# A change to a kernel

A Trainium2 kernel in raw Bass. Each change is traced through the code before it is run; then its result is given, and at the end why.

## The inputs

From the reference program:

~~~python
D_MODEL = 1024
BATCH = 1
SEQ = 2048
DEPTH = 1
DEC_BATCH = 8
DEC_SEQ = 1
PAST_LEN = 16384
PAGE_SIZE = 128
ML_HEADS = 4
ML_DK = D_MODEL // 8
ML_DV = D_MODEL // 8
ML_WIDTH = ML_HEADS * ML_DV
ML_QK_WIDTH = ML_HEADS * ML_DK
ML_CHUNK = 128
CM_HEADS = 4
CM_HEAD_DIM = D_MODEL // 8
CM_WIDTH = CM_HEADS * CM_HEAD_DIM
CM_CHUNK = 128
MIX_WIDTH = ML_WIDTH + CM_WIDTH
IN_SIZES = (ML_QK_WIDTH, ML_QK_WIDTH, ML_WIDTH, ML_WIDTH, ML_HEADS, ML_HEADS, CM_WIDTH, CM_WIDTH)
N_IN = sum(IN_SIZES)
D_FF = -(-8 * D_MODEL // (3 * 256)) * 256
N_MOD = 6
EPS = 1e-6
kernel_name = "hybrid_mlstm_chunkmlp_decode_step"
_drawn_inputs = setup_inputs
def setup_inputs(seed: int = 0) -> dict:
    key = jax.random.key(seed)
    ks = jax.random.split(key, 24)
    f = jnp.float32
    nrm = lambda k_, s: jax.random.normal(k_, s, f)
    inp = {}
    inp['x_prompt'] = nrm(ks[0], (BATCH, SEQ, D_MODEL))
    inp['x_sample'] = nrm(ks[1], (DEC_BATCH, DEC_SEQ, D_MODEL))
    inp['c_prompt'] = nrm(ks[2], (BATCH, D_MODEL))
    inp['c_sample'] = nrm(ks[3], (DEC_BATCH, D_MODEL))
    inp['state_mlstm_C'] = 0.5 * nrm(ks[4], (DEPTH, DEC_BATCH, ML_HEADS, ML_DV, ML_DK))
    inp['state_mlstm_n'] = 0.5 * nrm(ks[5], (DEPTH, DEC_BATCH, ML_HEADS, ML_DK))
    inp['state_mlstm_m'] = nrm(ks[6], (DEPTH, DEC_BATCH, ML_HEADS))
    inp['w_ada'] = nrm(ks[7], (DEPTH, D_MODEL, N_MOD * D_MODEL)) * D_MODEL ** -0.5
    inp['b_ada'] = 0.02 * nrm(ks[8], (DEPTH, N_MOD * D_MODEL))
    inp['g_norm1'] = 1.0 + 0.05 * nrm(ks[9], (DEPTH, D_MODEL))
    inp['w_in'] = nrm(ks[10], (DEPTH, D_MODEL, N_IN)) * D_MODEL ** -0.5
    f_bias = jnp.broadcast_to(jnp.linspace(3.0, 6.0, ML_HEADS, dtype=f), (DEPTH, ML_HEADS))
    i_bias = 0.1 * nrm(ks[11], (DEPTH, ML_HEADS))
    inp['b_gate'] = jnp.concatenate([i_bias, f_bias + 0.05 * nrm(ks[12], (DEPTH, ML_HEADS))], axis=-1)
    inp['g_mlstm_head'] = 1.0 + 0.05 * nrm(ks[13], (DEPTH, ML_HEADS, ML_DV))
    inp['ln_v_g'] = 1.0 + 0.05 * nrm(ks[14], (DEPTH, CM_HEADS, CM_HEAD_DIM))
    inp['ln_v_b'] = 0.02 * nrm(ks[15], (DEPTH, CM_HEADS, CM_HEAD_DIM))
    inp['w_s'] = nrm(ks[16], (DEPTH, CM_HEADS, CM_CHUNK, CM_CHUNK)) * CM_CHUNK ** -0.5
    inp['b_s'] = 1.0 + 0.1 * nrm(ks[17], (DEPTH, CM_HEADS, CM_CHUNK))
    inp['w_out'] = nrm(ks[18], (DEPTH, MIX_WIDTH, D_MODEL)) * MIX_WIDTH ** -0.5
    inp['g_norm2'] = 1.0 + 0.05 * nrm(ks[19], (DEPTH, D_MODEL))
    inp['w_gate_up'] = nrm(ks[20], (DEPTH, D_MODEL, 2 * D_FF)) * D_MODEL ** -0.5
    inp['w_down'] = nrm(ks[21], (DEPTH, D_FF, D_MODEL)) * D_FF ** -0.5
    inp['g_final'] = 1.0 + 0.05 * nrm(ks[22], (D_MODEL,))
    return inp
def setup_inputs(seed=0):
    import zlib
    import numpy as np
    out = dict(_drawn_inputs(seed))
    spreads = {}
    factors = {'g_mlstm_head': 4.37, 'ln_v_b': 2.856}
    for name, (base, spread) in spreads.items():
        noise = np.random.default_rng([zlib.crc32(name.encode()), seed]).standard_normal(out[name].shape)
        drawn = base * np.exp(spread * noise) if base else spread * noise
        out[name] = __import__('jax').numpy.asarray(drawn.astype(out[name].dtype))
    for name, factor in factors.items():
        out[name] = (out[name] * factor).astype(out[name].dtype)
    return out
~~~

## The kernel

This version passes the check below. Parts that the changes do not touch are left out, as marked.

~~~python
from contextlib import ExitStack
import concourse.bass as bass
from concourse import mybir
F32 = mybir.dt.float32
F32R = mybir.dt.float32r
BF16 = mybir.dt.bfloat16
ALU = mybir.AluOpType
ACT = mybir.ActivationFunctionType
AX = mybir.AxisListType
P = 128
D = 1024
KT = D // P
SEQ = 2048
BLK = 512
NBLK = SEQ // BLK
TT = BLK // P
H = 4
PN = P + 1
GRP = 32
HW = H * P
NB = 8
R = NB + 1
NMOD = 6
DFF = 2816
FT = DFF // P
N_IN = 6 * HW + 2 * H
Q0, K0, V0, O0, GATE0 = 0, HW, 2 * HW, 3 * HW, 4 * HW
# ... lines 28 to 30 left out
QSCALE = float(P) ** -0.5
MASKED = -1.0e30
IN_COLS = [c0 + P * i for c0 in (V0, K0, Q0, S0, O0, U0) for i in range(H)]
N_WIN = len(IN_COLS)
# ... lines 35 to 37 left out
S_DOWN = S_UP + 2 * FT
# ... lines 39 to 52 left out
THIN_AT = tuple(2 + 10 * g // 3 for g in range(FT // 2))
PART0 = ((0, BLK), (0, BLK), (BLK, D), (BLK, D))
# ... lines 55 to 61 stand in the diff
           9: ("C4", "C5"), 10: ("C6", "C7"), 11: ("ST",), 13: ("SN",)}
VECTOR_SAMPLES = {2: ("SG", "SV"), 3: ("SW",), 4: ("SD",), 7: ("C0", "C1"), 8: ("C2",), 9: ("C3", "C4"),
                  10: ("C5", "C6"), 11: ("ST",), "A0": ("C7", "SQ"), 13: ("SN",), "A2": ("SX",)}
QK_LOADS = {4: (0,), 5: (1,), 7: (2,), 11: (3,)}
N_ADA = NMOD * D // BLK
N_ADA0 = 4
# ... lines 68 to 74 stand in the diff
    def __init__(self, sem, per=0, before=0):
        self.sem, self.per, self.before = sem, per, before
    def at(self, blk, n):
        return blk * self.per + (self.before + n)
def hybrid_step(nc, x_prompt, x_sample, c_prompt, c_sample, state_C, state_n, state_m, w_ada, b_ada,
# ... lines 80 to 83 left out
    with ctx:
# ... lines 85 to 97 left out
        hT_hi, HT = new("hT_hi", [P, KT, BLK], F32R)
        hT_lo, HL = new("hT_lo", [P, KT, BLK], F32R)
# ... lines 100 to 106 left out
        raw, _ = new("raw", [P, 2, KT, P], F32)
# ... lines 108 to 111 left out
        qT = place("qT", [P, H, BLK], F32, U)
        kT = place("kT", [P, H, BLK], F32, U + 8 * kb)
        vT = place("vT", [P, H, BLK], F32, U + 16 * kb)
        v_tm = place("v_tm", [P, TT, H, PN], F32, U + 24 * kb)
        V = U + 32 * kb + 512
# ... lines 117 to 134 left out
        both = lambda ap: ap.rearrange("p (a b) -> p a b", b=HB)
# ... lines 136 to 143 left out
        R1 = place("R1", [P, BLK], F32, X1 + 12 * kb + 128)
        CN, _ = new("CN", [P, H, PN], F32)
# ... lines 146 to 151 left out
        wT, _ = new("wT", [P, H, P], F32)
        bias_cm, _ = new("bias_cm", [P, H, P], F32)
        g_fin, _ = new("g_fin", [P, D], F32)
        mask, _ = new("mask", [P, P], F32)
        ident, _ = new("ident", [P, P], F32)
        gw, _ = new("gw", [P, P + (KT - 1) * H], F32R)
        modT, _ = new("modT", [P, NMOD * KT], F32)
# ... lines 159 to 162 left out
        onecol, _ = new("onecol", [P, 1], F32)
# ... lines 164 to 173 left out
        WD, _ = new("WD", [P, TT, H], F32)
        dd, _ = new("dd", [P, 4, H], F32)
        SS, _ = new("SS", [P, TT, H], F32)
# ... lines 177 to 179 left out
        MV, _ = new("MV", [P, TT, H, 2], F32)
# ... lines 181 to 207 left out
        mod0 = place("mod0", [R, N_ADA0 * BLK], F32, X1 + 4 * kb)
# ... lines 209 to 224 left out
        w_raw = place("w_raw", [P, H, P], F32, X1 + 12 * kb)
        gw_raw = place("gw_raw", [P, 2, KT, H], F32, HL + 14 * kb)
        lnb_lh = place("lnb_lh", [2, H, P], F32, X1)
        cmb_rh = place("cmb_rh", [2, H, P], F32, X1 + 2 * kb)
# ... lines 229 to 245 left out
        wd_scratch = nc.dram_tensor("wd_scratch", [7, P, QM, BLK], F32).ap()
        banks = ctx.enter_context(nc.psum_tensor("banks", [P, 8, 512], F32))
        bank = [banks[:, i, :] for i in range(8)]
        G = bank[0:2]
        T = bank[2:4]
        SP_, EP_, N1, N2 = bank[4:8]
        def two_banks(first, step):
            return banks[:, first:first + step + 1:step, 0:2 * PN].rearrange("p b (h e) -> p b h e", e=PN)
        PV, QC, KV = two_banks(4, 2), two_banks(5, 2), two_banks(2, 1)
        s_gu = N1[:, 0:FT * 2 * NB].rearrange("p (i u b) -> p i u b", u=2, b=NB)
        VST_BANK = [T[0], T[1], N1, N2]
# ... lines 257 to 263 stand in the diff
        SEVEN_BANK = {P1: T, P2: T, P5: G, P6: (N1, N2), P7: T, P3: G, P4: T}
        sems = {}
        def sem(name):
            if name not in sems:
                sems[name] = ctx.enter_context(nc.semaphore(name))
            return sems[name]
# ... lines 270 to 289 left out
        def signal(name, per, before=0):
            return Signal(sem(name), per, before)
        down_rows_in = [sem(f"down_rows_in{i}") for i in range(3)]
        raw_in = [signal(f"raw_in{i}", 16 * (S_DOWN // 2 + 1)) for i in range(2)]
# ... lines 294 to 302 left out
        part_lo = signal("part_lo", 15)
# ... lines 304 to 310 stand in the diff
        act_ready = signal("act_ready", FT)
# ... lines 312 to 325 left out
        h32 = signal("h32", 2 * KT, KT)
        h_ready = signal("h_ready", 2 * KT, KT + 2)
# ... lines 328 to 330 left out
        gates_ps = signal("gates_ps", 1)
# ... lines 332 to 338 left out
        col_ps = signal("col_ps", 1)
# ... lines 340 to 346 stand in the diff
        a_done = signal("a_done", TT)
# ... lines 348 to 392 left out
        in_v = w_in[0].rearrange("(k p) n -> p k n", p=P)
        out_v = w_out[0].rearrange("(k p) n -> p k n", p=P)
        def pairs(t, slot):
            return t[:, slot].rearrange("p k n -> p (k n)").rearrange("p (k n) -> p k n", n=BLK)
# ... lines 397 to 403 left out
        thin_ev = signal("thin_ev", 0, 2)
        def thin_stage(t, n=BLK):
            st = stage[:, t] if t < N_ADA0 else (ada_stage if t < N_ADA else in_stage)[t % 2]
            return st[:, 0:KT * n].rearrange("p (k n) -> p k n", k=KT)
# ... lines 408 to 414 stand in the diff
            return qk_in[b // 2 % 3].sem, 64 * (1 + b // 6)
        def mod_rows(t):
            return mod0[:, t * BLK:(t + 1) * BLK] if t < N_ADA0 else mod_ring[:, t % 4]
        @block.sync
        def _(sp):
            sp.dma_start(xs[0:NB, :], c_sample).then_inc(sem("c_in"), 16)
            sp.dma_start(xs[NB:R, :], c_prompt).then_inc(sem("cp_in"), 16)
            sp.dma_start(mod0[:, :], b_ada[:, 0:N_ADA0 * BLK].broadcast_to([R, N_ADA0 * BLK]))\
# ... lines 423 to 435 stand in the diff
                if n < 2:
                    sp.wait_ge(lo_done.sem, lo_done.at(blk, S_DOWN + n - 1))
                    done = raw_in[n]
# ... lines 439 to 442 left out
                src = wd_scratch[(0, 2, 1, 5, 4, 3, 6)[prod], :, m0:m1, :]
                sp.dma_start(sev_flat(dst, m1 - m0).rearrange("p (k n) -> p k n", n=BLK), src).then_inc(done.sem, 16)
            def load_pair(blk, s, view, q, j):
                sp.wait_ge(lo_done.sem, lo_done.at(blk, s - 1))
                sp.dma_start(pairs(raw, s % 2), view[:, 2 * q:2 * q + 2, j * BLK:(j + 1) * BLK])\
                    .then_inc(raw_in[s % 2].sem, 16)
            def gate_row(done, dst, n, c0, c1):
                sp.dma_start(dst, gate_rows[n:n + 1, c0:c1].broadcast_to([P, c1 - c0])).then_inc(done.sem, 16)
            load_in(None, 0)
            load_in(None, 1)
            def sample_loads(s):
                if s == 3:
                    sp.wait_ge(sem("proj_out"), 16 * N_TH_IN)
                    for dst, src in ((proj[:, 0:GATE0], proj_rows[:, 0:GATE0]), (proj[:, GATE0:], proj_rows[:, U0:]),
                                     (sm["pg"][:, :], proj_rows[:, GATE0:U0])):
                        sp.dma_start(dst, src).then_inc(sem("proj_in"), 16)
# ... lines 459 to 477 left out
            def window_loads(blk, last=False):
                for s in range(2, N_WIN):
# ... lines 480 to 482 left out
                    if s == MAX_ROWS_AT:
                        sp.wait_ge(row_m.sem, row_m.at(blk, 1))
                        sp.dma_start(max_rows, R1[0:H, :]).then_inc(max_out.sem, 16)
# ... lines 486 to 490 left out
            def sp_block(blk):
# ... lines 492 to 499 left out
                with sp.Fori(0, FT) as i:
                    for u in range(2):
                        sp.wait_ge(lo_done.sem, lo_done.at(blk, S_UP + u - 1) + i * 2)
                        sp.dma_start(raw[:, u, :, :], up_v[:, :, bass.ds(i * P + u * DFF, P)])\
                            .then_inc(raw_in[u].sem, 16)
                for n in range(NSEV):
# ... lines 506 to 508 left out
                        sp.wait_ge(sem("wd_out"), 48 * SEVEN_K[n - len(SEVEN_K)][1])
# ... lines 510 to 517 stand in the diff
                    if s >= S_OUT + 2:
                        sp.wait_ge(sem("s_read"), s - 1 - S_OUT)
                def load_pair(s, view, q, j):
                    slot_free(s)
                    sp.dma_start(pairs(raw, s % 2), view[:, 2 * q:2 * q + 2, j * BLK:(j + 1) * BLK])\
                        .then_inc(raw_in[s % 2].sem, 16)
# ... lines 524 to 531 left out
                for n in range(2 * FT):
                    i, u = divmod(n, 2)
                    slot_free(S_UP + n)
                    sp.dma_start(raw[:, u, :, :], up_v[:, :, i * P + u * DFF:(i + 1) * P + u * DFF])\
                        .then_inc(raw_in[u].sem, 16)
# ... lines 537 to 550 left out
        def _(pool):
# ... lines 552 to 623 left out
            def down_sums():
# ... lines 625 to 628 left out
                def load(m):
                    pool.dma_start(wd_tmp[:, 1 - m % 2].rearrange("p (t j) n -> p t (j n)", t=2), pairs_v[m])\
                        .then_inc(wd_in[m % 2], 16)
# ... lines 632 to 737 left out
        def _(act):
# ... lines 739 to 760 left out
            act.wait_ge(sem("small_ps"), 1)
# ... lines 762 to 837 left out
            def first_product_out(blk):
                act.wait_ge(gated.sem, gated.at(blk, FT))
                for i in range(2):
                    if i == 0:
                        act.wait_ge(prod_ps.sem, prod_ps.at(blk, 1))
                    else:
                        act.wait_ge(slab_used.sem, slab_used.at(blk, sev_end(P1)))
                    act.activation(work[:, 2 + i], SEVEN_BANK[P1][i], ACT.Copy).then_inc(u_set.sem, 1)
            def high_part(blk, prod, i):
                m0, m1 = PIECES[i]
                if prod != P4:
                    first = {P5: 0, P7: 3, P6: 6, P3: 9}[prod] + i + 1
                    act.wait_ge(quad_sum.sem, quad_sum.at(blk, first if isinstance(blk, int) else 4 * QM))
                act.wait_ge(slab_used.sem, slab_used.at(blk, sev_end(prod - 2)))
                act.activation(part[:, m0:m1, 2 * (prod % 2), :], piece_source(blk, prod, m0, m1), ACT.Copy)\
                    .then_inc(part_hi.sem, 1)
            def scale_right(blk, rows):
                act.wait_ge(rs.sem, rs.at(blk, MEANS[1]))
                for i in rows:
                    act.activation(xn[:, KT // 2:KT, i, :],
                                   x_sb[:, i, BLK:D].rearrange("p (k e) -> p k e", e=P), ACT.Copy,
                                   scale=rrt[:, i:i + 1]).then_inc(right_scaled.sem, 1)
            def norm_tile(blk, n, k, a_col, b_col):
                act.wait_ge(trx.sem, trx.at(blk, n * KT + k + 1))
                act.wait_ge(h_ready.sem, h_ready.at(blk, n * KT + k - 1))
                ps = UP_NORM_BANK[k] if n == 0 else NT_BANK[k % 2] if n == 1 else FIRST_NORM_BANK[k]
                out = next_tmp[k % 2] if n == 1 else work[:, 2 + k % 2]
# ... lines 865 to 872 stand in the diff
                    act.wait_ge(e_done.sem, e_done.at(blk, h + 1))
                act.wait_ge(slab_used.sem, slab_used.at(blk, s + 1))
                act.activation(dst[:, h, :], G[s % 2][:, :], f, scale=scale).then_inc(evac.sem, 1)
# ... lines 876 to 893 left out
            def chunk_a(blk, c):
# ... lines 895 to 897 left out
                act.activation(k_tm[:, :, :], T[0][:, :], ACT.Copy).then_inc(ktm_done.sem, 1)
# ... lines 899 to 905 left out
            def act_block(blk, last, first=False):
                for step in PRE + MIX:
                    if isinstance(step, int):
                        if first and step == N_WIN // 2:
                            act.wait_ge(sem("gates_out"), 64)
                            act.wait_ge(sem("modT_ps"), 1 + N_ADA - N_ADA0)
                        if last and step == 12:
                            act.wait_ge(sem("C_upd"), NB)
                        if not (last and step == 8):
# ... lines 915 to 921 stand in the diff
                        if first and step == 8:
                            fetch("gf_in", g_fin[:, :], g_final.rearrange("(o d) -> o d", o=1).broadcast_to([P, D]))
                        if first and step + N_ADA0 + 1 in range(N_ADA0 + 2, N_ADA):
                            load_ada(step + N_ADA0 + 1)
                        if last and step in (0, 2):
                            load_states(step // 2)
# ... lines 928 to 948 stand in the diff
                        chunk_a(blk, int(step[1]))
# ... lines 950 to 960 left out
                def gate_pairs(pair_i):
                    for u in range(2):
                        act.wait_ge(slab_used.sem, slab_used.at(blk, S_UP + 1 + 2 * u) + pair_i * 4)
                        act.wait_ge(gated.sem, gated.at(blk, u) + pair_i * 2)
                        act.activation(work[:, 2], G[0][:, :], ACT.Sigmoid).then_inc(evac.sem, 1)
                        if last and u == 1:
                            act.wait_ge(sem("s_read"), pair_i * 4 + (N_OUT + 4))
                            act.activation(s_ev[:, :], SP_[:, :], ACT.Copy).then_inc(sem("s_evict"), 1)
# ... lines 969 to 972 left out
                        act.activation(part[:, bass.ds(pair_i, 1), 2 * u, :], quad[:, bass.ds(pair_i, 1), u, :],
                                       ACT.Copy).then_inc(act_hi_done.sem, 1)
# ... lines 975 to 1062 left out
            act.wait_ge(sem("small_set"), 3)
# ... lines 1064 to 1076 left out
        def _(ve):
# ... lines 1078 to 1080 left out
            def link(ins):
                at["n"] += 1
                ins.then_inc(chain.sem, 1)
                if at["blk"] is None:
                    ve.wait_ge(chain.sem, at["n"])
                else:
                    ve.wait_ge(chain.sem, chain.at(at["blk"], at["n"]))
# ... lines 1088 to 1101 left out
            ve.wait_ge(sem("small_ps"), 1)
            ve.tensor_copy(hTs[:, :, :], T[0][:, 0:KT * R]).then_inc(sem("small_set"), 1)
# ... lines 1104 to 1144 left out
            def add_groups(m, t, rows, n):
# ... lines 1146 to 1148 left out
                ve.sem_inc(thin_ev.sem, 1)
# ... lines 1150 to 1162 left out
            def turned(ps, m0, m1):
# ... lines 1164 to 1170 stand in the diff
            def middle_columns():
                ve.wait_ge(sem("modT_ps"), 7)
                ps = turned(SP_, 2, 5)
# ... lines 1174 to 1187 left out
            ve.wait_ge(sem("small_ps"), 2)
            link(ve.tensor_copy(prmT[:, :], T[0][:, 0:NPR]))
            mean_square(0, -1)
            ve.tensor_tensor(dg[:, :, :], ident[:, :].unsqueeze(1).broadcast_to([P, TT, P]),
                             each_head(rrt[:, :]), ALU.mult).then_inc(sem("small_set"), 1)
# ... lines 1193 to 1195 left out
            link(ve.tensor_copy(gw[:, 0:P // 2], raw_gates))
            ve.tensor_tensor(gw[:, P // 2:P], raw_gates, gw[:, 0:P // 2].bitcast(F32), ALU.subtract)
# ... lines 1198 to 1210 stand in the diff
            g = sm["g"]
# ... lines 1212 to 1408 left out
            def spatial(blk):
                for h in range(H):
                    ve.wait_ge(cms.sem, cms.at(blk, h + 1))
                    out = vsT[:, h, :].rearrange("p (c t) -> p c t", c=TT)
                    ve.scalar_tensor_tensor(out=out, in0=heads(CMS_BANK[h]),
                                            scalar=prmT[:, PR_LNG + h:PR_LNG + h + 1],
# ... lines 1415 to 1421 stand in the diff
                link(ve.tensor_tensor(work[:, 0], vsT[:, h, :], uT[:, h, :], ALU.mult))
# ... lines 1423 to 1433 left out
            def tile_ready(blk, phase, j, i, end):
                if i < TT - 1:
                    ve.wait_ge(tile_ps.sem, tile_ps.at(blk, (2 * phase + j) * (TT - 1) + i + 1))
                else:
                    ve.wait_ge(slab_used.sem, slab_used.at(blk, end))
# ... lines 1439 to 1453 left out
            def split_lo_seven(blk, n):
                (m0, m1), (src, hi, lo) = sev_product(n)[1], sev_slot(n)
                ve.wait_ge(hi_done.sem, hi_done.at(blk, S_DOWN + n + 1))
                src, hi, lo = (sev_flat(t, m1 - m0) for t in (src, hi, lo))
# ... lines 1458 to 1582 left out
            def ve_block(blk, last, first=False):
                at["blk"], at["n"] = blk, 0
                for step in PRE + MIX:
                    if isinstance(step, int):
                        if step + 2 <= N_WIN and not (last and step == SCANS_AT):
                            split_lo(blk, step + 2)
# ... lines 1589 to 1603 stand in the diff
                            if step == 10:
# ... lines 1605 to 1639 left out
                if last:
                    ve.tensor_copy(s_ev[:, :], N2[:, :]).then_inc(sem("s_evict"), 1)
# ... lines 1642 to 1659 left out
                def gate_tile(i, m=None, kappa=0, begins=False):
# ... lines 1661 to 1667 stand in the diff
                        for j in range(4):
                            down_sum(m, j)
                    ve.wait_ge(slab_used.sem, slab_used.at(blk, S_UP + 2) + i * 2)
                    ve.wait_ge(silu_done.sem, silu_done.at(blk, 1) + i)
                    out = quad[:, bass.ds(m, 1), kappa::2, :].rearrange("p o t e -> p (o t) e")
                    ve.tensor_tensor(out, both(work[:, 2]), both(G[1][:, :]), ALU.mult).then_inc(gated.sem, 1)
# ... lines 1674 to 1770 left out
        def _(pe):
            mm = pe.matmul
# ... lines 1773 to 1776 left out
            ins.then_inc(sem("small_ps"), 1)
            pe.wait_ge(sem("small_set"), 1)
            def thin(t, lhs, rows, n):
                pe.wait_ge(thin_ev.sem, thin_ev.at(0, t - 1))
# ... lines 1781 to 1787 left out
            pe.sem_inc(thin_ev.sem, 2)
            pe.sem_inc(h_ready.sem, 2)
# ... lines 1790 to 1792 left out
            pe.transpose(T[0][:, 0:NPR], prm[:, :], ident[0:NPR, 0:NPR]).then_inc(sem("small_ps"), 1)
            def spatial_constants(step):
                if step == 0:
# ... lines 1796 to 1815 stand in the diff
                        ins = mm(FIRST_NORM_BANK[k][:, i * P:(i + 1) * P], x_sb[:, i, k * P:(k + 1) * P],
                                 dg[:, i, :], start=True, stop=True)
                    ins.then_inc(trx.sem, 1)
            def turn_rows(out, rows, js):
                for n, j in enumerate(js):
                    ins = pe.transpose(out[:, j * R:(j + 1) * R], rows[:, n * P:(n + 1) * P], ident[0:R, 0:R])
# ... lines 1822 to 1833 stand in the diff
            def row_columns(row_ready, done):
                pe.wait_ge(sem("xs_in"), 16)
                pe.wait_ge(sem("small_set"), 3)
# ... lines 1837 to 1840 left out
                for k in range(KT):
                    ins = pe.transpose(T[1][:, k * NB:(k + 1) * NB], hrow[:, k * P:(k + 1) * P],
                                       ident[0:NB, 0:NB])
# ... lines 1844 to 1861 stand in the diff
            def for_samples(step):
# ... lines 1863 to 1884 left out
            pe.sem_inc(slab_used.sem, 1)
            def product(out, slot, rhs_hi, rhs_lo, tiles, start=True, stop=True, before_tile=None):
                for n, (k, r) in enumerate(tiles):
                    if before_tile is not None:
                        before_tile(k)
                    last = n == len(tiles) - 1
                    mm(out, w_lo[:, slot, k, :], rhs_hi[:, r, :], start=start and n == 0, stop=False)
                    mm(out, w_hi[:, slot, k, :], rhs_lo[:, r, :], start=False, stop=False)
                    ins = mm(out, w_hi[:, slot, k, :], rhs_hi[:, r, :], start=False, stop=stop and last)
                return ins
# ... lines 1895 to 1937 left out
            def tile_product(out, slot, x_hi, x_lo, k0, i, start, stop, before_k=None):
                lo, hi = pairs(w_lo, slot), pairs(w_hi, slot)
                t = slice(i * P, (i + 1) * P)
                for k in range(2):
                    if before_k is not None:
                        before_k(k0 + k)
                    mm(out, x_hi[:, k0 + k, t], lo[:, k, :], start=start and k == 0, stop=False)
                    mm(out, x_lo[:, k0 + k, t], hi[:, k, :], start=False, stop=False)
                    ins = mm(out, x_hi[:, k0 + k, t], hi[:, k, :], start=False, stop=stop and k == 1)
                return ins
# ... lines 1948 to 1988 left out
            def slab_ready(blk, s, j=0):
                pe.wait_ge(lo_done.sem, lo_done.at(blk, s + 1) + j)
# ... lines 1991 to 2007 left out
            def norm_out(blk, ks):
                for k in ks:
                    if k >= 2:
                        pe.wait_ge(h32.sem, h32.at(blk, KT + k - 1))
                    for i in range(TT):
                        if k % 4 == 0:
                            half_scaled = left_scaled if k == 0 else right_scaled
# ... lines 2015 to 2033 stand in the diff
                    w = slice(H * k, H * k + P)
                    pe.wait_ge(h_ready.sem, h_ready.at(blk, k + 1 - KT))
                    mm(EP_[:, :], gw[:, w], hT_lo[:, k, :], start=k == 0, stop=False)
                    ins = mm(EP_[:, :], gw[:, w], hT_hi[:, k, :], start=False, stop=k == KT - 1)
                ins.then_inc(gates_ps.sem, 1)
# ... lines 2039 to 2043 left out
            def decays(blk):
                pe.wait_ge(col_done.sem, col_done.at(blk, 1))
                pe.wait_ge(vtm_done.sem, vtm_done.at(blk, TT))
                mm(T[1][:, 0:TT * H], last_row[:, :], col[:, :, 32:32 + H], start=True, stop=True)\
                    .then_inc(wd_ps.sem, 1)
            def by_tokens(done, src, c, out):
                for h in range(H):
# ... lines 2051 to 2066 stand in the diff
                    pe.wait_ge(num_done.sem, num_done.at(blk, c))
                if c == 3:
# ... lines 2069 to 2075 stand in the diff
            def chunk_b(blk, c):
                t = slice(c * P, (c + 1) * P)
# ... lines 2078 to 2104 left out
            def finish_heads(blk):
                pe.wait_ge(hm_done.sem, hm_done.at(blk, TT))
                pe.wait_ge(ct_done.sem, ct_done.at(blk, TT))
                pe.wait_ge(cms_read.sem, cms_read.at(blk, 2))
                for h in range(H):
# ... lines 2110 to 2120 stand in the diff
            pe.sem_inc(gated.sem, 1)
            pe.sem_inc(silu_done.sem, 1)
            pe.sem_inc(ct_done.sem, 1)
# ... lines 2124 to 2150 stand in the diff
                        if n == 0:
                            pe.wait_ge(cms_read.sem, cms_read.at(blk, H))
                            pe.wait_ge(sem("s_ready"), 1)
                        if n % 2 == 0:
                            for r in (q, q + 1):
                                raw_ready(blk, S_OUT + n + r - q)
                                sample_pairs(N2, r % 2, s_mixp, 2 * r, j, r == 0, r == OUT_Q - 1)
                    slab_ready(blk, S_OUT + n)
# ... lines 2159 to 2165 stand in the diff
                                pe.wait_ge(done.sem, done.at(blk, k % H + 1))
# ... lines 2167 to 2174 left out
                    ins.then_inc(slab_used.sem, 1)
                up_norm(blk, last)
                if last:
                    pe.wait_ge(h32.sem, h32.at(blk, UP_NORM_BANK.index(EP_) + 1))
                    sample_turn(EP_, 1)
                def up_four(half_i, begin):
                    for pair in range(2):
                        slabs, n = half_i * 4, half_i * 2
                        for u in range(2):
                            c = 2 * pair + u
                            sample_at = -1 if not last or u == 1 else 1 if begin and c == 0 else 0
                            def samples():
                                for r in (c, c + 1):
                                    raw_ready(blk, S_UP + r, half_i * 32)
                                    sample_columns(SP_[:, r * P:(r + 1) * P], r % 2, s_hp)
                            if sample_at == 0:
# ... lines 2191 to 2197 stand in the diff
                                        sample_sum(EP_[:, KT * NB:])
                                    pe.wait_ge(h_ready.sem, h_ready.at(blk, k + 1))
                                product(G[0][:, :], 0, hT_hi, hT_lo, every, before_tile=ready)\
                                    .then_inc(slab_used.sem, 1)
                            else:
                                pe.wait_ge(gated.sem, gated.at(blk, pair) + n)
                                product(G[1][:, :], 1, hT_hi, hT_lo, every).then_inc(slab_used.sem, 1)
# ... lines 2205 to 2256 left out
~~~

## The check

Each version is built for the chip and then run in the instruction-level simulator with its race detector on. The run must end, and the outputs must be finite and agree with the reference within bounds. A version can fail by a data race, a semaphore race, a deadlock, NaN or inf, wrong values, a read of memory that it has not written, or a refusal by the build. The simulator fills memory that was never written with NaN and refuses most reads of bytes that still belong to an earlier tile. The race detector takes semaphore waits and drains, with what follows from them, as order. Queue order serves between TensorE's matmuls and transposes, except in the row-tile case below; on another engine it does not order a compute instruction's write after an earlier compute instruction's read, whatever the distance. It also counts as data races, when nothing orders them, two engines on one PSUM bank and 32-partition quadrant, reads included; two matmuls from different row tiles of one tiling mode into one bank and quadrant; and two Pool instructions in which different Q7 cores both read or both write the same 16 partitions, the cores being counted from each operand's start partition. A wait on an engine's compute instruction covers its earlier compute instructions. Most reads of SBUF or PSUM bytes last written under another tensor's name are refused, padding included.

## Change 1, to the kernel above

~~~diff
--- before.py
+++ after.py
@@ -55,7 +55,7 @@
 PART1 = ((BLK, D), (BLK, D), (0, BLK), (0, BLK))
 SUMS_AT = {1: 0, 2: 1, 3: 2, 4: 3, 5: 4, 6: 5, 7: 6, 8: 7, 9: 8, 10: 9, 11: 10, 12: 11}
 MAX_ROWS_AT = 9
-PRE = [0, 1, 2, 3, "R1", 4, "V0", "R2", 5, "V1", "R3", 6, "V2", 7, "R4", "V3", 8, 9, "COL", 10, "WD", 11]
+PRE = [0, 1, 2, 3, "R1", 4, "R2", 5, "R3", 6, 7, "R4", 8, 9, "COL", 10, "WD", 11]
 MIX = ["A0", 12, "B0", 13, "A1", 14, "B1", 15, "A2", "GV", 16, "B2", 17, "VST", 18, "A3", 19, "SO", "B3",
        20, "CMS", "CU0", 21, "CU1", "ML", 22, "CU2", 23, "CU3"]
 SAMPLES = {2: ("SG", "SV"), 3: ("SW",), 4: ("SD",), 6: ("SC",), 7: ("C0", "C1"), 8: ("C2", "C3"),
@@ -68,7 +68,7 @@
 SCANS_AT = 6
 TH_IN = N_ADA
 N_TH_IN = 7
-TURN_AT = range(2, 2 + N_ADA - N_ADA0)
+TURN_AT = range(3, 3 + N_ADA - N_ADA0)
 PR_G1, PR_G2, PR_HEAD, PR_LNG, PR_GF = 0, 8, 16, 20, 24
 NPR = 32
 class Signal:
@@ -257,7 +257,8 @@
         ML_BANK = [T[0], T[1], SP_, EP_]
         CMS_BANK = [SP_, EP_, N1, N2]
         NT_BANK = [SP_, EP_, N1, N2]
-        FIRST_NORM_BANK = [EP_, G[0], SP_, N1, N2, T[0], G[1], T[1]]
+        V_BANK = [G[0], G[1], T[0], T[1]]
+        FIRST_NORM_BANK = V_BANK + [SP_, N1, N2, EP_]
         UP_NORM_BANK = [G[0], SP_, EP_, N1, N2, T[0], T[1], G[1]]
         OUT_BANK = [G[0], T[0], T[1], G[1]]
         DOWN_BANK = [T[0], T[1], G[0], G[1]]
@@ -304,7 +305,7 @@
         hi_done = signal("hi_done", NSLAB)
         lo_done = signal("lo_done", NSLAB)
         slab_used = signal("slab_used", NSLAB, 1)
-        evac = signal("evac", N_WIN + FT, 1)
+        evac = signal("evac", N_WIN - H + FT, 1)
         silu_done = signal("silu_done", FT, 1)
         gated = signal("gated", FT, 1)
         act_hi_done = signal("act_hi_done", FT)
@@ -340,7 +341,7 @@
         col_done = signal("col_done", 1)
         wd_ps = signal("wd_ps", 1)
         wd_done = signal("wd_done", 1)
-        vtr = signal("vtr", TT)
+        vtr = signal("vtr", TT - 1)
         vtm_done = signal("vtm_done", TT)
         ktr = signal("ktr", TT)
         row_e = signal("row_e", 1)
@@ -408,7 +409,7 @@
         def thin_landed(t):
             return 16 * (1 + t // 4 + min(t // 4, N_ADA // 4 - 1))
         def thin_bank(t):
-            return (G if t < N_ADA0 else (N1, N2) if t < N_ADA else T)[t % 2]
+            return ((N1, N2) if t < N_ADA else T)[t % 2]
         def thin_rows(t):
             return proj_gates[0:NB, :] if t == TH_IN + N_TH_IN - 1 else proj_row
         def qk_ready(b):
@@ -423,13 +424,16 @@
                 .then_inc(sem("bada_in"), 16)
             for t in range(N_ADA0):
                 sp.dma_start(thin_stage(t), ada_v[:, :, t * BLK:(t + 1) * BLK]).then_inc(thin_in[t].sem, 16)
-            def load(blk, s, src, nk):
+            def fetch_in(s):
+                if s < H:
+                    sp.dma_start(pairs(raw, s % 2), in_v[:, 2 * s:2 * s + 2, V0:V0 + BLK]).then_inc(raw_in[s % 2].sem, 16)
+                else:
+                    c = IN_COLS[s]
+                    sp.dma_start(raw[:, s % 2, :, :], in_v[:, :, c:c + P]).then_inc(raw_in[s % 2].sem, 16)
+            def load_in(blk, s):
                 if blk is not None:
                     sp.wait_ge(lo_done.sem, lo_done.at(blk, s - 1))
-                sp.dma_start(raw[:, s % 2, 0:nk, :], src).then_inc(raw_in[s % 2].sem, 16)
-            def load_in(blk, s):
-                c = IN_COLS[s]
-                load(blk, s, in_v[:, :, c:c + P], KT)
+                fetch_in(s)
             def load_seven(blk, n):
                 prod, (m0, m1), _, _ = sev_product(n)
                 dst = sev_slot(n)[0]
@@ -510,8 +514,7 @@
                     load_seven(blk, n)
                 for s in range(2):
                     sp.wait_ge(lo_done.sem, lo_done.at(blk, NSLAB - 2 + s))
-                    c = IN_COLS[s]
-                    sp.dma_start(raw[:, s, :, :], in_v[:, :, c:c + P]).then_inc(raw_in[s].sem, 16)
+                    fetch_in(s)
             def sp_last(blk):
                 def slot_free(s):
                     sp.wait_ge(lo_done.sem, lo_done.at(blk, s - 1))
@@ -865,8 +868,19 @@
                 act.activation(out, both(ps[:, :]) if n == 1 else ps[:, :], ACT.Identity,
                                scale=a_col[:, k:k + 1], bias=b_col[:, k:k + 1]).then_inc(h32.sem, 1)
             def mix_slab(blk, s):
+                if s < H - 1:
+                    return
+                if s == H - 1:
+                    for i in range(TT):
+                        if i < TT - 1:
+                            act.wait_ge(vtr.sem, vtr.at(blk, i + 1))
+                        else:
+                            act.wait_ge(slab_used.sem, slab_used.at(blk, H))
+                        act.activation(v_tm[:, i, :, 0:P], V_BANK[i][:, :].rearrange("p (h e) -> p h e", h=H),
+                                       ACT.Copy).then_inc(vtm_done.sem, 1)
+                    return
                 h = s % H
-                dst, f, scale = [(vT, ACT.Copy, 1.0), (kT, ACT.Copy, 1.0), (qT, ACT.Copy, QSCALE),
+                dst, f, scale = [None, (kT, ACT.Copy, 1.0), (qT, ACT.Copy, QSCALE),
                                  (vsT, ACT.Copy, 1.0), (sigT, ACT.Copy, 1.0),
                                  (uT, ACT.Gelu_apprx_tanh, 1.0)][s // H]
                 if dst is sigT:
@@ -915,7 +929,8 @@
                             mix_slab(blk, step)
                             if step + 2 <= N_WIN:
                                 split_hi(blk, step + 2)
-                        if first and step == 0:
+                        if first and step == 1:
+                            act.wait_ge(h_ready.sem, h_ready.at(0, 0))
                             act.wait_ge(sem("xs_in"), 16)
                             act.activation(tmp0[:, :], xs[0:NB, :], ACT.Square, accum_out=sm["sums"][:, :])\
                                 .then_inc(sem("ss1s"), 1)
@@ -928,21 +943,16 @@
                         for piece in SAMPLES.get(step, ()) if last else ():
                             for_samples(piece)
                     elif step == "GV":
-                        act.wait_ge(evac.sem, evac.at(blk, 4 * H))
+                        act.wait_ge(evac.sem, evac.at(blk, 3 * H))
                         act.activation(vsT[:, :, :], vsT[:, :, :], ACT.Gelu_apprx_tanh)\
                             .then_inc(gv_done.sem, 1)
                     elif step == "SO":
-                        act.wait_ge(evac.sem, evac.at(blk, 5 * H))
+                        act.wait_ge(evac.sem, evac.at(blk, 4 * H))
                         act.activation(sigT[:, :, :], sigT[:, :, :], ACT.Sigmoid).then_inc(so_done.sem, 1)
                     elif step == "R2":
                         gate_log(blk)
                     elif step == "R4":
                         gate_weights(blk, last)
-                    elif step[:-1] == "V":
-                        c = int(step[1])
-                        act.wait_ge(vtr.sem, vtr.at(blk, c + 1))
-                        act.activation(v_tm[:, c, :, 0:P], T[c % 2].rearrange("p (h e) -> p h e", h=H),
-                                       ACT.Copy).then_inc(vtm_done.sem, 1)
                     elif step[:-1] == "A":
                         if last and step == "A0":
                             act.wait_ge(sem("C_upd"), 6)
@@ -1164,7 +1174,7 @@
                 return ps[:, m0 * KT * R:m1 * KT * R].rearrange("p (m k r) -> p m k r", r=R, k=KT)
             def first_columns():
                 ve.wait_ge(sem("modT_ps"), 1)
-                link(ve.tensor_copy(modT[:, 0:2 * KT].rearrange("p (m k) -> p m k", k=KT), turned(T[1], 0, 2)[:, :, :, NB]))
+                link(ve.tensor_copy(modT[:, 0:2 * KT].rearrange("p (m k) -> p m k", k=KT), turned(EP_, 0, 2)[:, :, :, NB]))
                 ve.scalar_tensor_tensor(out=A1[:, :], in0=modT[:, KT:2 * KT], scalar=1.0,
                                         in1=prmT[:, PR_G1:PR_G1 + KT], op0=ALU.add, op1=ALU.mult)\
                     .then_inc(sem("small_set"), 1)
@@ -1198,13 +1208,13 @@
             def spatial_constants(step):
                 if step == 0:
                     ve.wait_ge(sem("small_ps"), 3)
-                    ve.tensor_copy(wT[:, :, :], T[0][:, :]).then_inc(sem("small_set"), 1)
+                    ve.tensor_copy(wT[:, :, :], N2[:, :]).then_inc(sem("small_set"), 1)
                 elif step == 1:
                     ve.wait_ge(sem("small_ps"), 4)
-                    ve.tensor_copy(cmb_rh[0:1, :, :], T[0][0:1, :]).then_inc(sem("small_set"), 1)
+                    ve.tensor_copy(cmb_rh[0:1, :, :], SP_[0:1, :]).then_inc(sem("small_set"), 1)
                 elif step == 2:
                     ve.wait_ge(sem("small_ps"), 5)
-                    ve.tensor_copy(bias_cm[:, :, :], T[0][:, :]).then_inc(sem("small_set"), 1)
+                    ve.tensor_copy(bias_cm[:, :, :], N2[:, :]).then_inc(sem("small_set"), 1)
             q8, k8, v8 = (proj[:, c:c + HW] for c in (Q0, K0, V0))
             by_head = lambda a: a.rearrange("b (h e) -> b h e", h=H)
             wi8, wg8, s8, rd8 = (sm["quant"][:, 4 * i:4 * i + 4] for i in (1, 2, 0, 3))
@@ -1415,7 +1425,7 @@
                                             in1=bias_cm[:, h, :].unsqueeze(1).broadcast_to([P, TT, P]),
                                             op0=ALU.mult, op1=ALU.add).then_inc(cms_read.sem, 1)
             def gate_u(blk, h):
-                ve.wait_ge(evac.sem, evac.at(blk, 5 * H + h + 1))
+                ve.wait_ge(evac.sem, evac.at(blk, 4 * H + h + 1))
                 ve.wait_ge(cms_read.sem, cms_read.at(blk, h + 1))
                 if h > 0:
                     ve.wait_ge(cu_ready.sem, cu_ready.at(blk, h))
@@ -1589,15 +1599,15 @@
                         if step == 0 and not first:
                             final_scale(range(TT // 2, TT)).then_inc(y_done.sem, 1)
                         if first:
-                            spatial_constants(step)
+                            spatial_constants(step - 1)
                             if step == 3:
                                 ve.wait_ge(sem("gb_in"), 32)
-                            if step == 2:
+                            if step == 3:
                                 link(sample_norm("ss1s", "ms1s", "r1s", g1b[:, :]))
                                 modulate(0, 1, "h1s")
                             if N_ADA0 <= step + 3 < N_ADA:
                                 modulation(step + 3)
-                            if step == 4:
+                            if step == 5:
                                 sample_columns("h1T_ps", "h1T_set")
                             if step == 8:
                                 middle_columns()
@@ -1661,7 +1671,7 @@
                     split_lo(blk, S_UP + 1, j=i * 2)
                     if not begins:
                         tile_low(i + -1, m if kappa else m + -1, 1 - kappa)
-                    ve.wait_ge(evac.sem, evac.at(blk, N_WIN + 1) + i)
+                    ve.wait_ge(evac.sem, evac.at(blk, N_WIN - H + 1) + i)
                     ve.tensor_tensor(work[:, 2], work[:, 2], G[0][:, :], ALU.mult).then_inc(silu_done.sem, 1)
                     split_lo(blk, S_UP + 2, j=i * 2)
                     if first and kappa == 1:
@@ -1796,20 +1806,19 @@
                     pe.wait_ge(sem("ws_masked"), 1)
                     pe.wait_ge(h32.sem, h32.at(0, 0))
                     for h in range(H):
-                        ins = pe.transpose(T[0][:, h * P:(h + 1) * P], w_raw[:, h, :], ident[:, :])
+                        ins = pe.transpose(N2[:, h * P:(h + 1) * P], w_raw[:, h, :], ident[:, :])
                     ins.then_inc(sem("small_ps"), 1)
                 elif step == 1:
                     pe.wait_ge(sem("small_set"), 4)
-                    mm(T[0][0:1, :], onecol[:, :], wT[:, :, :].rearrange("s h t -> s (h t)"), start=True, stop=True)\
+                    mm(SP_[0:1, :], onecol[:, :], wT[:, :, :].rearrange("s h t -> s (h t)"), start=True, stop=True)\
                         .then_inc(sem("small_ps"), 1)
                 elif step == 2:
                     pe.wait_ge(sem("small_set"), 5)
                     pe.wait_ge(sem("cmb_in"), 32)
+                    pe.wait_ge(thin_ev.sem, thin_ev.at(0, N_ADA0 + 2))
                     for h in range(H):
-                        ins = mm(T[0][:, h * P:(h + 1) * P], lnb_lh[:, h, :], cmb_rh[:, h, :], start=True, stop=True)
+                        ins = mm(N2[:, h * P:(h + 1) * P], lnb_lh[:, h, :], cmb_rh[:, h, :], start=True, stop=True)
                     ins.then_inc(sem("small_ps"), 1)
-                elif step == 3:
-                    pe.wait_ge(sem("small_set"), 6)
             def first_norm(ks):
                 for k in ks:
                     for i in range(TT):
@@ -1822,12 +1831,11 @@
                 ins.then_inc(sem("modT_ps"), 1)
             thin(2, hTs, R, BLK)
             pe.wait_ge(sem("small_set"), 2)
-            first_norm((0, 2))
+            first_norm((0, 1))
             thin(3, hTs, R, BLK)
-            pe.wait_ge(thin_ev.sem, thin_ev.at(0, N_ADA0 - 1))
-            first_norm((1, 3))
+            first_norm((2, 3))
             pe.wait_ge(thin_ev.sem, thin_ev.at(0, N_ADA0))
-            turn_rows(T[1], mod0, range(2 * KT))
+            turn_rows(EP_, mod0, range(2 * KT))
             first_norm(range(4, KT - 1))
             pe.wait_ge(sem("small_set"), 3)
             first_norm((KT - 1,))
@@ -1844,18 +1852,23 @@
                 ins.then_inc(sem(done), 1)
             def modulation(step):
                 t = step + 3
+                if t in (N_ADA0 + 1, N_ADA0 + 3):
+                    pe.wait_ge(sem("small_set"), 4 if t == N_ADA0 + 1 else 6)
                 if N_ADA0 <= t < N_ADA:
                     thin(t, hTs, R, BLK)
                 if step in TURN_AT:
-                    t = step + 2
+                    t = step + 1
+                    if t == N_ADA0:
+                        pe.wait_ge(sem("small_set"), 5)
                     pe.wait_ge(thin_ev.sem, thin_ev.at(0, t + 1))
                     if t == 10:
                         pe.wait_ge(row_n.sem, row_n.at(0, 1))
                     turn_rows(SP_ if t < 10 else EP_, mod_rows(t), range(4 * t, 4 * t + 4))
-                spatial_constants(step)
-                if step == 3:
+                spatial_constants(step - 1)
+                if step == 4:
+                    pe.wait_ge(vtm_done.sem, vtm_done.at(0, TT))
                     row_columns("h1s", "h1T_ps")
-                if step == 5:
+                if step == 6:
                     pe.wait_ge(sem("h1T_set"), 1)
                 if step in (9, 11):
                     pe.wait_ge(sem("mod_read"), 1 if step == 9 else 2)
@@ -2015,19 +2028,6 @@
                             pe.wait_ge(half_scaled.sem, half_scaled.at(blk, i + 1))
                         ins = pe.transpose(NT_BANK[k % 2][:, i * P:(i + 1) * P], xn[:, k, i, :], ident[:, :])
                     ins.then_inc(trx.sem, 1)
-            def first_products():
-                slab_ready(0, 0)
-                for k in range(KT):
-                    w = slice(H * k, H * k + P)
-                    if k == 0:
-                        pe.wait_ge(h32.sem, h32.at(0, FIRST_NORM_BANK.index(G[0]) + 1 - KT))
-                    pe.wait_ge(h_ready.sem, h_ready.at(0, k + 1 - KT))
-                    mm(EP_[:, :], gw[:, w], hT_lo[:, k, :], start=k == 0, stop=False)
-                    ins = mm(EP_[:, :], gw[:, w], hT_hi[:, k, :], start=False, stop=k == KT - 1)
-                    if k == KT - 1:
-                        ins.then_inc(gates_ps.sem, 1)
-                    ins = product(G[0][:, :], 0, hT_hi, hT_lo, [(k, k)], start=k == 0, stop=k == KT - 1)
-                ins.then_inc(slab_used.sem, 1)
             def gates(blk):
                 pe.wait_ge(h32.sem, h32.at(blk, 0))
                 for k in range(KT):
@@ -2051,16 +2051,10 @@
                     ins = pe.transpose(out[:, h * P:(h + 1) * P], src[:, h, c * P:(c + 1) * P],
                                        ident[:, :])
                 ins.then_inc(done.sem, 1)
-            def v_tokens(blk, c):
-                if c == 0:
-                    pe.wait_ge(evac.sem, evac.at(blk, H))
-                if c >= 2:
-                    pe.wait_ge(vtm_done.sem, vtm_done.at(blk, c - 1))
-                by_tokens(vtr, vT, c, T[c % 2])
             def chunk_a(blk, c):
                 t = slice(c * P, (c + 1) * P)
                 if c == 0:
-                    pe.wait_ge(evac.sem, evac.at(blk, 2 * H))
+                    pe.wait_ge(evac.sem, evac.at(blk, H))
                     pe.wait_ge(wd_done.sem, wd_done.at(blk, 1))
                 else:
                     pe.wait_ge(ct_done.sem, ct_done.at(blk, c))
@@ -2069,7 +2063,7 @@
                     pe.wait_ge(vstm_done.sem, vstm_done.at(blk, 1))
                 by_tokens(ktr, kT, c, T[0])
                 if c == 0:
-                    pe.wait_ge(evac.sem, evac.at(blk, 3 * H))
+                    pe.wait_ge(evac.sem, evac.at(blk, 2 * H))
                 for h in range(H):
                     ins = mm(SP_[:, h * P:(h + 1) * P], kT[:, h, t], qT[:, h, t], start=True, stop=True)
                 ins.then_inc(a_done.sem, 1)
@@ -2110,11 +2104,30 @@
                     for c in range(TT):
                         ins = pe.transpose(ML_BANK[h][:, c * P:(c + 1) * P], hm[:, c, h, :], ident[:, :])
                     ins.then_inc(hmtr.sem, 1)
-            def mix_slab(blk, s):
+            def v_slab(blk, s, first):
                 slab_ready(blk, s)
                 if s == 0:
                     pe.wait_ge(sev_read.sem, sev_read.at(blk, 0))
-                pe.wait_ge(evac.sem, evac.at(blk, max(s - 1, 0)))
+                    pe.wait_ge(evac.sem, evac.at(blk, 0))
+                for i in range(TT):
+                    if first and s == 0:
+                        pe.wait_ge(h32.sem, h32.at(0, i + 1 - KT))
+                    def ready(k):
+                        pe.wait_ge(h_ready.sem, h_ready.at(0, k + 1 - KT))
+                    ins = tile_product(V_BANK[i][:, :], s % 2, hT_hi, hT_lo, 2 * s, i, s == 0, s == H - 1,
+                                       before_k=ready if first and i == 0 else None)
+                    if s == H - 1 and i < TT - 1:
+                        ins.then_inc(vtr.sem, 1)
+                ins.then_inc(slab_used.sem, 1)
+            def mix_slab(blk, s, first):
+                if s < H:
+                    v_slab(blk, s, first)
+                    return
+                slab_ready(blk, s)
+                if s < H + 2:
+                    pe.wait_ge(vtm_done.sem, vtm_done.at(blk, s - H + 1))
+                else:
+                    pe.wait_ge(evac.sem, evac.at(blk, s - 1 - H))
                 product(G[s % 2][:, :], s % 2, hT_hi, hT_lo, every).then_inc(slab_used.sem, 1)
             pe.sem_inc(out_read.sem, 1)
             pe.sem_inc(evac.sem, 1)
@@ -2124,27 +2137,24 @@
             handlers = {"R1": gates, "COL": columns, "WD": decays, "VST": vs_tokens, "CMS": spatial,
                         "ML": finish_heads}
             def pe_block(blk, last, first=False):
-                if first:
-                    first_products()
-                else:
+                if not first:
                     gates(blk)
                 for step in PRE + MIX:
                     if isinstance(step, int):
-                        if not (first and step == 0):
-                            mix_slab(blk, step)
+                        mix_slab(blk, step, first)
+                        if first and step == 1:
+                            gates(blk)
                         if first:
                             modulation(step)
                         for piece in SAMPLES.get(step, ()) if last else ():
                             for_samples(piece)
                     elif step in ("COL", "WD", "VST", "CMS", "ML"):
                         handlers[step](blk)
-                    elif step[0] == "V":
-                        v_tokens(blk, int(step[1]))
                     elif step[0] == "A":
                         chunk_a(blk, int(step[1]))
                     elif step[0] == "B":
                         chunk_b(blk, int(step[1]))
-                pe.wait_ge(evac.sem, evac.at(blk, N_WIN - 1))
+                pe.wait_ge(evac.sem, evac.at(blk, N_WIN - 1 - H))
                 for n in range(N_OUT):
                     j, q = divmod(n, OUT_Q)
                     if last:
@@ -2159,7 +2169,7 @@
                     for i in range(TT):
                         ready = None
                         if n == 0 and i == TT - 1:
-                            pe.wait_ge(evac.sem, evac.at(blk, N_WIN))
+                            pe.wait_ge(evac.sem, evac.at(blk, N_WIN - H))
                         if n < OUT_Q and i == 0:
                             def ready(k):
                                 done = mix_ready if k < H else cu_ready
@@ -2191,7 +2201,7 @@
                                 samples()
                             slab_ready(blk, S_UP + c, slabs)
                             if u == 0:
-                                pe.wait_ge(evac.sem, evac.at(blk, N_WIN + pair) + n)
+                                pe.wait_ge(evac.sem, evac.at(blk, N_WIN - H + pair) + n)
                                 pe.wait_ge(silu_done.sem, silu_done.at(blk, pair) + n)
                                 def ready(k):
                                     if last and begin and pair == 0 and k == KT - 2:
~~~

### Trace

1. Hunks in order.
- PRE: the four "V" steps go.
- TURN_AT: range(2,10) becomes range(3,11).
- Banks: V_BANK = G0, G1, T0, T1; FIRST_NORM_BANK becomes G0, G1, T0, T1, SP_, N1, N2, EP_.
- Signals: evac per block 24+22 becomes 20+22; vtr per block 4 becomes 3.
- thin_bank: N1/N2 for every t < 12.
- SP: `fetch_in` loads two k-rows by 512 columns for s < 4; `load` is removed; the block tail uses `fetch_in`.
- ACT: mix_slab does nothing for s = 0..2 and copies four V banks to v_tm at s = 3; Square moves to step 1; evac thresholds drop by H.
- DVE: first columns from EP_; spatial copies from N2, SP_, N2; calls one step later; evac thresholds drop.
- PE: spatial constants in N2/SP_; norm order; modulation schedule; `first_products` and `v_tokens` removed; `v_slab` added; evac waits drop.

2. V arithmetic. Slab s loads rows k = 2s, 2s+1 and columns 1024..1535 through `pairs(raw, s % 2)`, [128, 2, 512], the same bytes as raw[:, slot]. `tile_product(V_BANK[i], s % 2, hT_hi, hT_lo, 2 * s, i, s == 0, s == H - 1)` uses x[:, 2s+k, token tile i] as stationary and 512 weight columns as moving: one bank of fp32, tokens on partitions. Start is set only at s=0, k=0; stop only at s=3, k=1. The result is x·Wv, heads in blocks of 128, and the copy's "p (h e)" view matches v_tm. Each bank holds a single open group, so the PSUM page's warning about two `first_mm` groups in one bank does not apply. Four slabs times two cover k = 0..7.

3. Do the V banks clash with the first norm? In the first block, slab 0 waits `h32.at(0, i + 1 - KT)`, that is i+1. Norm tiles are evacuated in order and tile k = i is in V_BANK[i], so value i+1 covers exactly that bank. `h_ready.at(0, k + 1 - KT)` is k+3, less the 2 of `pe.sem_inc(h_ready.sem, 2)`: tile k is split. Tile i=0 makes this wait for k = 2s, 2s+1, and PE order carries it to i = 1..3.

4. V banks to v_tm. At s=3, tiles 0..2 raise vtr 1..3 and tile 3 raises slab_used; ACT waits vtr i+1, then `slab_used.at(blk, H)`. vtr per block 3 equals the increments. PE slab 4 (G0) waits vtm_done 1 and slab 5 (G1) waits 2, which are the copies of those banks. T0 and T1: slab 6 waits evac 1, an ACT instruction after all four copies, so later T users are ordered. In block 0 row_columns writes T[1] at step 4, and `pe.wait_ge(vtm_done.sem, vtm_done.at(0, TT))` precedes it.

5. Evac counts. ACT now increments for s = 4..23, 20 times. Slab s ≥ 6 reuses the bank of s-2, whose number is s-2-4+1 = s-5; the wait is s-1-H = s-5. At s=6 that is 1, at 14 it is 9, at 23 it is 18. K done = 4, Q = 8, vs = 12, sig = 16, u head h = 16+h+1: these agree with the chunk_a, GV, SO and gate_u lines. Output: G0's last is slab 22, number 19 = N_WIN-1-H; G1 is 20. Up: `N_WIN - H + 1 + i`, and PE `N_WIN - H + pair`. All agree.

6. Later blocks: are G1, T0 and T1 free at slab 0? The visible waits are `sev_read.at(blk, 0)` and `evac.at(blk, 0)`, full counts of the preceding block. P3 sits in G and P4 in T, and the sev_read total would cover both; its increments are left out.

7. Preamble banks. prm is turned into T[0]; small_set 2 (after prmT) is awaited before first_norm((0, 1)), so T[0] at k=2 is free. Thin 0..3 alternate N1/N2. `thin_ev.at(0, N_ADA0)` precedes k = 5, 6 there. EP_ receives turned mod0; first_columns reads EP_ and raises small_set 3, awaited before k=7 writes EP_. Then gates at step 1 wait `h32.at(blk, 0)` = 8, so EP_, N1, N2 and SP_ are all read out.

8. First-block steps by hand.
- Step 1: slab 1, gates in EP_, thin 4 in N1, w_raw to N2 (small_ps 3). DVE step 1 copies wT (small_set 4).
- Step 2: t=5 waits small_set 4, thin 5 in N2; SP_[0:1] (small_ps 4); DVE small_set 5.
- Step 3: thin 6 in N1 after its thin_ev 7 (thins 0..4 read); turn of t=4 waits small_set 5 and then writes SP_; N2 constant waits `thin_ev.at(0, N_ADA0 + 2)`, so thin 5 has been read.
- Step 4: t=7 waits small_set 6, thin 7 in N2.
No bank is overwritten early. DVE does spatial before modulation in each step and PE's thin needs nothing later, so there is no cycle.

9. Turn schedule: does the mod_ring of four survive? At step s DVE writes slot (s+3)%4, last holding t = s-1, turned at PE step s-2. DVE's row waits on thin s+3, which PE issues afterwards; a wait on that matmul covers the turn. modT_ps reaches 7 with t=9 at step 8, where DVE's middle_columns waits for it; PE step 8 needs DVE steps only up to 6, and ACT's older evacs. t=10 at step 9 waits row_n; t=11 falls at step 10, before the step-11 wait for mod_read 2. The DVE call that reads those columns is left out.

10. Moved reads of overlaid memory. lnb_lh and cmb_rh (X1) are now read by PE at step 3, just ahead of the R1 rows. DVE's own `small_ps` 5 wait in step 3 comes before R1, so DVE row writes follow. mod0 is read by DVE in modulate at step 3; thereafter modulation(6) runs, ending in `ve.sem_inc(thin_ev.sem, 1)`. The link that would have to precede that sequencer increment is left out.

11. Square at ACT step 1 has lost the slab_used wait that mix_slab(0) gave; `h_ready.at(0, 0)` = 10 replaces it, meaning all eight tiles are split. h_ready needs no later ACT instruction, so it resolves.

12. The same lost wait: `split_hi(blk, step + 2)` at steps 0..2 rewrites the w_hi slot of slab `step`. mix_slab used to wait `slab_used.at(blk, s + 1)` just before. Whether split_hi waits by itself is left out. The same function serves slab 24, from the output phase. This stays open.

13. Last block: for_samples "SG" and "SV" run at step 2, while G and T hold open sums. Their banks are left out. Other left-out users of `load` or of evac thresholds cannot be checked either.

14. Deadlock: ACT's load_ada at steps 1 and 2 follows PE thins 4 and 5, which need small_set 4 from DVE step 1 and hi of slab 2 from ACT step 0, all earlier. row_columns at step 4 needs DVE step 3 and ACT step 3. No cycle appears.

15. Weighing. Every printed count, bank and threshold agrees. The riskiest new access is the four V sums held open in G and T; it is closed by the h32 wait, vtr, and `vtm_done.at(blk, s - H + 1)`. The main remaining risk is the unseen split_hi wait (a race), then the sample banks. The forecast is a pass.

Verdict before the run: it passes the check (chance of passing: 69 in 100).

### Result

The version passed the check. It also gave the right result on a Trainium2 chip.

## Why change 1 passed

A near version failed with a data race:

~~~text
PsumBankConflict: PSUM bank conflict (core 0): PE WRITE(banks) and the earlier DVE READ(banks) both use PSUM bank 4, partitions 0-31, and nothing orders them: the earlier instruction is DVE instruction #58 and engine PE is only synchronized with DVE instructions through #56.
Prior Instruction I-3950 : DVE TensorCopy wait:S[small_ps]>=4 out=[dt.float32@cmb_rh_188_set:[[512, 1], [1, 512]]] in=[dt.float32@banks_set+2048:[[4096, 1], [1, 512]]]  update:S[small_set]++1
[cut]
~~~

From that version to this one:

~~~diff
--- before.py
+++ after.py
@@ -1859,4 +1859,6 @@
                 if step in TURN_AT:
                     t = step + 1
+                    if t == N_ADA0:
+                        pe.wait_ge(sem("small_set"), 5)
                     pe.wait_ge(thin_ev.sem, thin_ev.at(0, t + 1))
                     if t == 10:
~~~

The tightest place is `SP_` in the first block. At step 2 PE's `mm(SP_[0:1, :], ...)` raises `small_ps` to 4, and DVE's `tensor_copy(cmb_rh[0:1, :, :], SP_[0:1, :])` reads it and raises `small_set` to 5. At step 3 `t = step + 1` is 4, which is `N_ADA0`, so `turn_rows` writes `SP_`. The only other wait just before it, `thin_ev.at(0, t + 1)`, is 7: DVE's sums through thin 4, which `modulation(step + 3)` issues in DVE step 1, before the copy in step 2. It does not cover the copy.

The line `pe.wait_ge(sem("small_set"), 5)` closes this. Without it the near version failed: the message names the DVE TensorCopy with `S[small_ps]>=4`, destination `cmb_rh` and source `banks_set+2048`, which is bank 4 (`SP_`), with PE synchronized through #56 only, against #58. The PE instruction is cut; likely it is the turn of t = 4. Before change 1 the constants went through `T[0]` while the turns went to `SP_`, so the pair did not exist.

The rule is in the message, and the PSUM page agrees: two engines on one bank and quadrant must be ordered, whatever the bytes. The chip run gave the right result.

The trace in hindsight. Step 8 decided it: "turn of t=4 waits small_set 5 and then writes SP_", with the count right (hTs 1, dg 2, A1 3, wT 4, cmb_rh 5). Step 15 ranked the V sums above this access, which the near run shows to be the fragile one. Steps 6, 10, 12 and 13 rested on left-out lines (the `sev_read` increments, DVE's `modulation`, `split_hi`, the sample banks), and step 3 on an unprinted order of the norm tiles. The pass shows that the checker finds no race in any of them.

To carry over. When a change moves a short-lived PSUM result into a bank that another producer soon writes, find the wait that covers its last reader, and check that a semaphore already awaited there counts that read rather than an earlier one on the same engine.
